# A change to a kernel

A Trainium2 kernel in raw Bass. Each change is traced through the code before it is run; then its result is given, and at the end why.

## The inputs

From the reference program:

~~~python
D_MODEL = 1024
BATCH = 1
SEQ = 256
DEPTH = 1
MOBA_HEADS = 8
MOBA_HEAD_DIM = 128
MOBA_WIDTH = MOBA_HEADS * MOBA_HEAD_DIM
MOBA_BLOCK = 256
MOBA_TOPK = 3
MOBA_QUERY_CHUNK = 64
DN_HEADS = 8
DN_KEY_DIM = 128
DN_VALUE_DIM = 128
DN_QK = DN_HEADS * DN_KEY_DIM
DN_V = DN_HEADS * DN_VALUE_DIM
DN_CONV = 4
DN_CHUNK = 64
IN_SIZES = (MOBA_WIDTH, MOBA_WIDTH, MOBA_WIDTH, DN_QK, DN_QK, DN_V, DN_V, DN_HEADS, DN_HEADS, D_MODEL, D_MODEL)
IN_WIDTH = sum(IN_SIZES)
N_EXPERTS = 64
N_GROUPS = 8
TOPK_GROUPS = 4
TOP_K = 8
EXPERT_DIM = 256
SHARED_DIM = 256
ROUTED_SCALE = 2.5
DISPATCH_BLOCK = 128
LN_EPS = 1e-5
RMS_EPS = 1e-6
L2_EPS = 1e-6
DEEPNORM_ALPHA = (2 * DEPTH) ** 0.25
DEEPNORM_BETA = (8 * DEPTH) ** -0.25
kernel_name = "moba_gdn_gated_merge_moe_deepnorm"
_drawn_inputs = setup_inputs
def setup_inputs(seed: int = 0) -> dict:
    key = jax.random.key(seed)
    ks = jax.random.split(key, 24)
    def nrm(k, shape, scale):
        return jax.random.normal(k, shape, jnp.float32) * scale
    dt = jnp.exp(jax.random.uniform(ks[4], (DEPTH, DN_HEADS), jnp.float32, math.log(1e-3), math.log(1e-1)))
    return {
        "x": nrm(ks[0], (BATCH, SEQ, D_MODEL), 1.0),
        "w_in": nrm(ks[1], (DEPTH, D_MODEL, IN_WIDTH), D_MODEL ** -0.5),
        "dn_conv_w": nrm(ks[2], (DEPTH, DN_CONV, 2 * DN_QK + DN_V), DN_CONV ** -0.5),
        "dn_a_log": jnp.log(jax.random.uniform(ks[3], (DEPTH, DN_HEADS), jnp.float32, 1.0, 16.0)),
        "dn_dt_bias": jnp.log(jnp.expm1(dt)),
        "dn_norm_w": 1.0 + nrm(ks[5], (DEPTH, DN_VALUE_DIM), 0.02),
        "w_branch_a": nrm(ks[6], (DEPTH, MOBA_WIDTH, D_MODEL), MOBA_WIDTH ** -0.5),
        "w_branch_b": nrm(ks[7], (DEPTH, DN_V, D_MODEL), DN_V ** -0.5),
        "w_out": nrm(ks[8], (DEPTH, D_MODEL, D_MODEL), D_MODEL ** -0.5 * DEEPNORM_BETA),
        "ln1_g": 1.0 + nrm(ks[9], (DEPTH, D_MODEL), 0.02),
        "ln1_b": nrm(ks[10], (DEPTH, D_MODEL), 0.02),
        "w_router": nrm(ks[11], (DEPTH, D_MODEL, N_EXPERTS), D_MODEL ** -0.5),
        "router_bias": nrm(ks[12], (DEPTH, N_EXPERTS), 0.01),
        "w_gate_e": nrm(ks[13], (DEPTH, N_EXPERTS, D_MODEL, EXPERT_DIM), D_MODEL ** -0.5),
        "w_up_e": nrm(ks[14], (DEPTH, N_EXPERTS, D_MODEL, EXPERT_DIM), D_MODEL ** -0.5),
        "w_down_e": nrm(ks[15], (DEPTH, N_EXPERTS, EXPERT_DIM, D_MODEL), EXPERT_DIM ** -0.5 * DEEPNORM_BETA),
        "w_gate_s": nrm(ks[16], (DEPTH, D_MODEL, SHARED_DIM), D_MODEL ** -0.5),
        "w_up_s": nrm(ks[17], (DEPTH, D_MODEL, SHARED_DIM), D_MODEL ** -0.5),
        "w_down_s": nrm(ks[18], (DEPTH, SHARED_DIM, D_MODEL), SHARED_DIM ** -0.5 * DEEPNORM_BETA),
        "ln2_g": 1.0 + nrm(ks[19], (DEPTH, D_MODEL), 0.02),
        "ln2_b": nrm(ks[20], (DEPTH, D_MODEL), 0.02),
    }
def setup_inputs(seed=0):
    import zlib
    import numpy as np
    out = dict(_drawn_inputs(seed))
    spreads = {}
    factors = {'dn_norm_w': 2.895, 'ln2_g': 2.837, 'ln2_b': 2.949}
    for name, (base, spread) in spreads.items():
        noise = np.random.default_rng([zlib.crc32(name.encode()), seed]).standard_normal(out[name].shape)
        drawn = base * np.exp(spread * noise) if base else spread * noise
        out[name] = __import__('jax').numpy.asarray(drawn.astype(out[name].dtype))
    for name, factor in factors.items():
        out[name] = (out[name] * factor).astype(out[name].dtype)
    return out
~~~

## The kernel

This version passes the check below. Parts that the changes do not touch are left out, as marked.

~~~python
from contextlib import ExitStack
import numpy as np
import concourse.bass as bass
from concourse import mybir
F32 = mybir.dt.float32
F32R = mybir.dt.float32r
I32 = mybir.dt.int32
BF16 = mybir.dt.bfloat16
ALU = mybir.AluOpType
ACT = mybir.ActivationFunctionType
AX = mybir.AxisListType
P = 128
D = 1024
T = 256
TT = T // P
KC = D // P
H = 8
DH = 128
NE = 64
FE = 256
# ... lines 21 to 29 left out
QK_SCALE = DH ** -0.5
# ... lines 31 to 67 left out
        self.engine, self.semaphore = engine, semaphore
        self.count, self.trip = 0, None
    def did(self, instruction):
        instruction.then_inc(self.semaphore, 1)
        self.count += 1
    def settle(self):
        value = self.count
        if self.trip is not None:
            value = self.trip[0] * self.trip[1] + self.count
        self.engine.wait_ge(self.semaphore, value)
    def then(self, instruction):
        self.did(instruction)
        self.settle()
    def enter(self, i, per):
        self.trip, self.start = (i, per), self.count
    def leave(self, trips):
        per = self.trip[1]
        assert self.count - self.start == per, (self.count - self.start, per)
        self.count, self.trip = self.start + trips * per, None
# ... lines 87 to 92 left out
def build(nc, ctx, x, w_in, dn_conv_w, dn_a_log, dn_dt_bias, dn_norm_w, w_branch_a, w_branch_b, w_out, ln1_g, ln1_b,
          w_router, router_bias, w_gate_e, w_up_e, w_down_e, w_gate_s, w_up_s, w_down_s, ln2_g, ln2_b, table, out):
    def sem(name):
        return ctx.enter_context(nc.semaphore(name))
    place = {}
    def at(name, shape, offset, dtype=F32):
        t = nc.alloc_sbuf_tensor_at(name, shape, dtype, offset=offset)
        place[name] = offset + -(-int(np.prod(shape[1:])) * (2 if dtype == BF16 else 4) // 32) * 32
        return t
    SLOT = 2048
    RING = 16512
    MIXW = RING + 12 * SLOT * 4
# ... lines 105 to 116 stand in the diff
    vb = at("vb", [P, TT, H, DH], place["kd0"])
# ... lines 118 to 124 stand in the diff
    v_nat = at("v_nat", [P, TT, DH], place["qkT"])
    score = at("score", [P, 3, P], place["v_nat"])
# ... lines 127 to 136 stand in the diff
    normw = at("normw", [P, 1], place["alog"])
# ... lines 138 to 146 left out
    smx = at("smx", [P, 8], place["nbeg"])
    eps_l2 = at("eps_l2", [P, 1], place["smx"])
    eps_rms = at("eps_rms", [P, 1], place["eps_l2"])
# ... lines 150 to 156 stand in the diff
    assert END <= nc.sbuf_usable_end, (END, nc.sbuf_usable_end)
    L = at("L", [P, TT, H, P], RING + 6 * SLOT * 4)
# ... lines 159 to 173 left out
    def c(name, n=None):
        a = const[:, CONST[name][0]:CONST[name][1]]
        return a if n is None else a.rearrange("p (n c) -> p n c", n=n)
    ident = c("ident")
    bank = [ctx.enter_context(nc.psum_tensor(f"bank{i}", [P, 512], F32)) for i in range(8)]
# ... lines 179 to 185 stand in the diff
    proj_done = sem("proj_done")
    conv_step, act_done = sem("conv_step"), sem("act_done")
    v_turned, vb_done = sem("v_turned"), sem("vb_done")
    sq_done, sumsq_done, norm_act, norm_set = sem("sq_done"), sem("sumsq_done"), sem("norm_act"), sem("norm_set")
    pair_done, pair_set, kd_set = sem("pair_done"), sem("pair_set"), sem("kd_set")
    masked, lm_turned = sem("masked"), sem("lm_turned")
# ... lines 192 to 199 stand in the diff
    rout_in, shared_in, ln2_in = sem("rout_in"), [sem("gate_s_in"), sem("up_s_in"), sem("down_s_in")], sem("ln2_in")
    exp_in = [sem(f"exp_in{n}") for n in range(12)]
    x1_turned, x1T_vec, x1T_act = sem("x1_turned"), sem("x1T_vec"), sem("x1T_act")
    x1hi_set, x1lo_set = sem("x1hi_set"), sem("x1lo_set")
    log_done, logT_set, log_turned, sco_set = sem("log_done"), sem("logT_set"), sem("log_turned"), sem("sco_set")
# ... lines 205 to 213 left out
    wa_v = w_branch_a[0].rearrange("(k p) n -> p k n", p=P)
    wb_v = w_branch_b[0].rearrange("(k p) n -> p k n", p=P)
    wo_v = w_out[0].rearrange("(k p) n -> p k n", p=P)
    PAIRS, BATCH = NE // 2, 4
    x1r = at("x1r", [P, TT, 2, KC, P], place["const"], F32R)
    yr = at("yr", [P, 2, D], place["x1r"], F32R)
# ... lines 220 to 225 stand in the diff
    xg = [xg0, xg1]
    pick = at("pick", [P, TT, BATCH * SLOTS], TEMP, F32R)
# ... lines 228 to 236 left out
    w_gu_s = at("w_gu_s", [P, 2, KC, FE], MIXW)
# ... lines 238 to 251 left out
    wsum = at("wsum", [P, TT], place["top"])
# ... lines 253 to 267 stand in the diff
    PASSES = T // SLOTS
    block = ctx.enter_context(nc.Block())
    @block.sync
    def _(sp):
# ... lines 272 to 274 left out
        sp.dma_start(conv_rows[:], dn_conv_w[0].rearrange("j (c p) -> (j c) p", p=P)).then_inc(early_in, 16)
        sp.dma_start(dtb[:], dn_dt_bias[0:1, :].to_broadcast([P, H])).then_inc(vec_in, 16)
# ... lines 277 to 327 stand in the diff
        with sp.If(sp.value_load(most_i[0:1, 0:1], min_val=0, max_val=T) > SLOTS):
            with sp.Fori(1, PASSES) as q:
# ... lines 330 to 332 left out
        sp.dma_start(out[0].rearrange("(t p) d -> p t d", p=P), x_nat[:]).then_inc(out_sent, 16)
        sp.wait_ge(out_sent, 16)
    @block.tensor
    def _(pe):
# ... lines 337 to 343 stand in the diff
        pe.wait_ge(x_in, 16)
        pe.wait_ge(early_in, 48)
        for b in range(4):
            for n in range(4):
                k, t = 2 * b + n // 2, n % 2
# ... lines 349 to 356 stand in the diff
        pe.wait_ge(ab_set, 1)
# ... lines 358 to 361 left out
        pe.wait_ge(gate_vec, GATE_G)
# ... lines 363 to 385 stand in the diff
                for n in range(3):
# ... lines 387 to 463 left out
        for n in range(4):
            pe.wait_ge(rms_act, n + 1)
# ... lines 466 to 517 stand in the diff
            last.then_inc(x1_turned, 1)
# ... lines 519 to 637 left out
    def _(act):
        A = nc.scalar.activation
        act.sem_inc(act_done, 4)
        act.sem_inc(vb_done, 2)
# ... lines 642 to 654 stand in the diff
        s.then(A(g_e[:, :, 0:H], g_abs[:], ACT.Exp, scale=-1.0))
        act.wait_ge(const_set, 6)
# ... lines 657 to 662 stand in the diff
        for n in range(TT * H):
            act.wait_ge(wide_done, n // 4 + 1)
            A(edist[:, n], bank[n // 4][:, (n % 4) * P:(n % 4 + 1) * P], ACT.Abs,
              bias=ngc[:, n:n + 1]).then_inc(dist_done, 1)
# ... lines 667 to 669 left out
        A(edist[:], edist[:], ACT.Exp, scale=-1.0).then_inc(dist_done, 1)
        nc.scalar.preload_act_table_set("silu_and_others")
        act.wait_ge(gate_vec, GATE_ALL)
        with act.Fori(0, H // 2) as i:
# ... lines 674 to 686 stand in the diff
                    A(vb[:, t, bass.ds(h, 1)].rearrange("p a c -> p (a c)"), bank[6][:, t * P:(t + 1) * P], ACT.Copy,
                      scale=beta[:, t, bass.ds(h, 1)]).then_inc(vb_done, 1)
        nc.scalar.preload_act_table_set("natural_log_exp_and_others")
        act.wait_ge(act_done, 4 + 4 * H)
        with act.Fori(0, H // 2) as i:
# ... lines 692 to 700 left out
            for b in range(2):
                h = i * 2 + b
                act.wait_ge(pair_done, h + 3)
                A(kd0[:, bass.ds(h, 1)].rearrange("p a c -> p (a c)"), bank[4 + b][:, 0:P], ACT.Copy,
                  scale=e_last[:, bass.ds(h, 1)]).then_inc(kd_set, 1)
# ... lines 706 to 727 left out
        def pair(t, n):
            return t[:, 2 * n:2 * n + 2].rearrange("p h t -> p (h t)")
        for n in range(4):
            A(pair(osq, n), pair(oT, n), ACT.Square).then_inc(rms_act, 1)
        for n in range(4):
            act.wait_ge(rms_mm, n + 1)
            A(pair(osq, n), bank[4 + n][:], ACT.Ln, scale=1.0 / DH, bias=eps_rms[:]).then_inc(rms_act, 1)
# ... lines 735 to 769 stand in the diff
            A(moment[:, t, 1:2], moment[:, t, 1:2], ACT.Ln, bias=eps_ln[:]).then_inc(ln_act, 1)
            act.wait_ge(ln_act, 2 * t + 1)
            A(moment[:, t, 1:2], moment[:, t, 1:2], ACT.Exp, scale=-0.5).then_inc(ln_act, 1)
# ... lines 773 to 790 left out
        def expert_pass(q):
# ... lines 792 to 794 left out
            with act.Fori(0, NE // 8) as i:
                for m in range(4):
# ... lines 797 to 808 left out
                    for s in range(2):
                        A(yr[:, 0, s * 512:(s + 1) * 512], bank[1 + s][:], ACT.Copy,
                          scale=wslot[:, b:b + 1]).then_inc(yhi_set, 1)
# ... lines 812 to 816 left out
        for t in range(TT):
            act.wait_ge(ln2_vec, 8 * t + 5)
# ... lines 819 to 839 stand in the diff
        v.tensor_copy(conv_w[:], bank[4][:, 0:96]).then_inc(xT_vec, 1)
        dve.wait_ge(ab_done, 1)
        v.tensor_copy(abT[:], bank[5][0:16, 0:T]).then_inc(ab_set, 1)
# ... lines 843 to 851 left out
        s.then(v.scalar_tensor_tensor(decay_g[:], g_u[:], -1.0, alog[:].unsqueeze(1).to_broadcast(per_head),
                                      ALU.mult, ALU.mult))
        assert s.count == GATE_G
# ... lines 855 to 860 stand in the diff
# ... lines 861 to 863 left out
        assert s.count == GATE_CUM
# ... lines 865 to 870 stand in the diff
                                     c("tri").unsqueeze(1).to_broadcast(wide), ALU.mult, ALU.mult))
# ... lines 872 to 878 stand in the diff
            s.enter(i, 24)
            for b in range(2):
                h = i * 2 + b
                for n, first in enumerate((8, 0, 16)):
                    def tap(j):
                        return conv_w[:, bass.ds(h + (j * 24 + first), 1)]
                    dve.wait_ge(proj_done, h * 4 + (n + 1))
                    dve.wait_ge(act_done, h * 4 + (n + 1))
                    s.then(v.tensor_scalar(acc[:, n], bank[n][:, 0:T], tap(3), None, ALU.mult))
                    for d in range(1, 4):
# ... lines 889 to 894 stand in the diff
# ... lines 895 to 956 left out
        def pair(t, n):
            return t[:, 2 * n:2 * n + 2].rearrange("p h t -> p (h t)")
        for n in range(4):
            dve.wait_ge(rms_act, 9 + n)
            v.tensor_tensor(pair(oT, n), pair(oT, n), pair(osq, n), ALU.mult).then_inc(rms_vec, 1)
        for n in range(4):
# ... lines 963 to 1006 stand in the diff
# ... lines 1007 to 1014 left out
                s.then(v.tensor_scalar(x_nat[:, t], x_nat[:, t], moment[:, t, 0:1], moment[:, t, 1:2],
                                       ALU.subtract, ALU.mult))
# ... lines 1017 to 1023 stand in the diff
# ... lines 1024 to 1145 left out
~~~

## The check

Each version is built for the chip and then run in the instruction-level simulator with its race detector on. The run must end, and the outputs must be finite and agree with the reference within bounds. A version can fail by a data race, a semaphore race, a deadlock, NaN or inf, wrong values, a read of memory that it has not written, or a refusal by the build. The simulator fills memory that was never written with NaN and refuses most reads of bytes that still belong to an earlier tile. The race detector takes semaphore waits and drains, with what follows from them, as order. Queue order serves between TensorE's matmuls and transposes, except in the row-tile case below; on another engine it does not order a compute instruction's write after an earlier compute instruction's read, whatever the distance. It also counts as data races, when nothing orders them, two engines on one PSUM bank and 32-partition quadrant, reads included; two matmuls from different row tiles of one tiling mode into one bank and quadrant; and two Pool instructions in which different Q7 cores both read or both write the same 16 partitions, the cores being counted from each operand's start partition. A wait on an engine's compute instruction covers its earlier compute instructions. Most reads of SBUF or PSUM bytes last written under another tensor's name are refused, padding included.

## Change 1, to the kernel above

~~~diff
--- before.py
+++ after.py
@@ -105,12 +105,16 @@
     REST = MIXW + 32768
     ring = at("ring", [P, 12, SLOT], RING)
     mixw = at("mixw", [P, 2, 4, KC, P], MIXW)
+    xhi = at("xhi", [P, KC, T], RING, F32R)
+    xlo = at("xlo", [P, KC, T], place["xhi"], F32R)
+    whi = at("whi", [P, 4, KC, P], place["xlo"], F32R)
+    wlo = at("wlo", [P, 4, KC, P], place["whi"], F32R)
     x_nat = at("x_nat", [P, TT, D], REST)
     xT = at("xT", [P, KC, T], place["x_nat"])
     const = at("const", [P, NCONST], place["xT"])
     sga = at("sga", [P, KC, T], place["const"])
-    yaT = at("yaT", [P, H, T], place["sga"])
-    szT = at("szT", [P, H, T], place["yaT"])
+    yahi = at("yahi", [P, H, T], place["sga"], F32R)
+    szT = at("szT", [P, H, T], place["yahi"])
     kT1 = at("kT1", [P, H, P], place["szT"])
     qd1 = at("qd1", [P, H, P], place["kT1"])
     kd0 = at("kd0", [P, H, P], place["qd1"])
@@ -118,7 +122,7 @@
     TEMP = place["vb"]
     acc = at("acc", [P, 3, T], TEMP)
     v_act = at("v_act", [P, T], place["acc"])
-    conv_rows = at("conv_rows", [96, P], RING)
+    conv_rows = at("conv_rows", [96, P], place["szT"])
     w_ab = at("w_ab", [P, KC, 16], place["conv_rows"])
     kn = at("kn", [P, 2, 2 * T], TEMP)
     qkT = at("qkT", [P, 2, T], TEMP)
@@ -127,10 +131,17 @@
     prob = at("prob", [P, 3, P], place["score"])
     probT = at("probT", [P, 3, P], place["prob"])
     gtmp = at("gtmp", [P, 2, T], place["probT"])
-    merged = at("merged", [P, 2, T], place["v_nat"])
+    vT = at("vT", [P, T], place["probT"] + T * 4)
+    merged = at("merged", [P, T], TEMP)
+    mhi = at("mhi", [P, 2, T], place["merged"], F32R)
+    mlo = at("mlo", [P, 2, T], place["mhi"], F32R)
+    assert place["mlo"] <= place["probT"]
     SMALL = max(place["v_act"], place["gtmp"])
     conv_w = at("conv_w", [P, 96], SMALL)
     abT = at("abT", [16, T], place["w_ab"])
+    szhi = at("szhi", [P, H, T], place["x_nat"], F32R)
+    szlo = at("szlo", [P, H, T], place["kd0"], F32R)
+    yalo = at("yalo", [P, H, T], RING + 11 * SLOT * 4, F32R)
     ab = at("ab", [P, TT, 16], place["conv_w"])
     dtb = at("dtb", [P, H], place["ab"])
     alog = at("alog", [P, H], place["dtb"])
@@ -150,7 +161,6 @@
     one = at("one", [P, 1], place["eps_rms"])
     eps_ln = at("eps_ln", [P, 1], place["one"])
     ones = at("ones", [P, P], place["eps_ln"])
-    zeros = at("zeros", [P, 512], place["kd0"], BF16)
     stats = at("stats", [P, TT, 2, 6], place["ones"])
     moment = at("moment", [P, TT, 2], place["stats"])
     END = place["moment"]
@@ -179,7 +189,8 @@
     x_in, early_in, vec_in, ln1_in = sem("x_in"), sem("early_in"), sem("vec_in"), sem("ln1_in")
     mix_in = [[sem(f"mix_in{b}{k}") for k in range(4)] for b in range(2)]
     const_set = sem("const_set")
-    x_turned, xT_vec, xT_act = sem("x_turned"), sem("xT_vec"), sem("xT_act")
+    x_turned, xT_vec, xhi_set, xlo_set = sem("x_turned"), sem("xT_vec"), sem("xhi_set"), sem("xlo_set")
+    whi_set, wlo_set = sem("whi_set"), [sem("wlo_even_set"), sem("wlo_odd_set")]
     ab_done, ab_set = sem("ab_done"), sem("ab_set")
     gate_vec, gate_act = sem("gate_vec"), sem("gate_act")
     cum_done, wide_done, dist_done = sem("cum_done"), sem("wide_done"), sem("dist_done")
@@ -192,8 +203,12 @@
     inv_mm, inv_act, inv_vec = sem("inv_mm"), sem("inv_act"), sem("inv_vec")
     scan_mm, scan_act, scan_vec = sem("scan_mm"), sem("scan_act"), sem("scan_vec")
     rms_act, rms_vec, rms_mm = sem("rms_act"), sem("rms_vec"), sem("rms_mm")
-    att_act, att_mm, att_vec = sem("att_act"), sem("att_mm"), sem("att_vec")
-    mer_act, mer_vec = sem("mer_act"), sem("mer_vec")
+    score_done, att_vec = sem("score_done"), sem("att_vec")
+    vT_turned, p_turned, pv_done = sem("vT_turned"), sem("p_turned"), sem("pv_done")
+    qk_set, vT_set, exp_set, ga_set = sem("qk_set"), sem("vT_set"), sem("exp_set"), sem("ga_set")
+    v_set, probT_set, yahi_set, yalo_set = sem("v_set"), sem("probT_set"), sem("yahi_set"), sem("yalo_set")
+    szhi_set, szlo_set = sem("szhi_set"), sem("szlo_set")
+    gb_set, mer_vec, mhi_set, mlo_set = sem("gb_set"), sem("mer_vec"), sem("mhi_set"), sem("mlo_set")
     ln_act, ln_vec = sem("ln_act"), sem("ln_vec")
     out_sent = sem("out_sent")
     load_turn = sem("load_turn")
@@ -220,6 +235,7 @@
     xg0 = at("xg0", [P, 2, KC, P], place["szT"])
     w_rout = at("w_rout", [P, KC, NE], place["qd1"])
     r_bias = at("r_bias", [P, NE], place["w_rout"])
+    zeros = at("zeros", [P, 512], place["r_bias"], BF16)
     pos = at("pos", [P, TT, NE + 2 * BATCH], place["r_bias"])
     wgt = at("wgt", [P, TT, NE + 2 * BATCH], place["pos"])
     xg1 = at("xg1", [P, 2, KC, P], place["kd0"])
@@ -253,15 +269,19 @@
     most = at("most", [P, 1], place["wsum"])
     most_i = at("most_i", [P, 1], SMALL, I32)
     ln1v = at("ln1v", [P, 2, D], place["szT"])
-    def tiles_of(phase, h):
+    def tile_of(phase, h, k):
         def w(name):
             return w_in_v[:, :, bass.ds(COL[name] + h * P, P)]
         if phase == 0:
-            return [w("kb"), w("qb"), w("vb"), w("z")]
+            return w(("kb", "qb", "vb", "z")[k])
         if phase == 1:
-            return [w("qa"), w("ka"), w("va"), w("ga")]
-        return [w("gb"), wb_v[:, :, bass.ds(h * P, P)], wa_v[:, :, bass.ds(h * P, P)],
-                wo_v[:, bass.ds(h, 1), :].rearrange("p a (k c) -> p (a k) c", k=KC)]
+            return w(("qa", "ka", "va", "ga")[k])
+        if k == 0:
+            return w("gb")
+        if k == 1:
+            before = 0 if isinstance(h, int) and h == 0 else h - 1
+            return wo_v[:, bass.ds(before, 1), :].rearrange("p a (k c) -> p (a k) c", k=KC)
+        return (wb_v if k == 2 else wa_v)[:, :, bass.ds(h * P, P)]
     GATE_G, GATE_WIDE, GATE_CUM, GATE_ALL = 5, 6, 11, 14
     DIST_BANKS, SCAN_MM, LN_VEC = 18, 12, 16
     ROUT_SEL, ROUT_MOST = 32, 37
@@ -277,51 +297,58 @@
         sp.dma_start(alog[:], dn_a_log[0:1, :].to_broadcast([P, H])).then_inc(vec_in, 16)
         sp.dma_start(normw[:], dn_norm_w[0].rearrange("(p a) -> p a", a=1)).then_inc(vec_in, 16)
         def load(phase, i, b):
-            for k, src in enumerate(tiles_of(phase, i * 2 + b)):
-                sp.dma_start(mixw[:, b, k], src).then_inc(mix_in[b][k], 16)
+            for k in range(4):
+                sp.dma_start(mixw[:, b, k], tile_of(phase, i * 2 + b, k)).then_inc(mix_in[b][k], 16)
+        def load_freed(phase, i, b):
+            for w in wlo_set:
+                sp.wait_ge(w, i * 4 + (16 * phase + 2 * b - 2))
+            sp.sem_inc(load_turn, 1)
+            load(phase, i, b)
         for b in range(2):
             load(0, 0, b)
-        def load_weights(names, pair, b):
-            for n in names:
-                w = (w_gate_e, w_up_e, w_down_e)[n]
-                for a in range(2):
-                    src = w[0, bass.ds(pair * 2 + a, 1)].rearrange("a (p k) n -> p (a k n)", p=P)
-                    sp.dma_start(ring[:, 6 * b + 3 * a + n], src).then_inc(exp_in[6 * b + 3 * a + n], 16)
+        def load_expert(pair, b, parts):
+            for n in parts:
+                w = (w_gate_e, w_up_e, w_down_e)[n % 3]
+                src = w[0, bass.ds(pair * 2 + n // 3, 1)].rearrange("a (p k) n -> p (a k n)", p=P)
+                sp.dma_start(ring[:, 6 * b + n], src).then_inc(exp_in[6 * b + n], 16)
         for phase in range(3):
-            with sp.Fori(1 if phase == 0 else 0, H // 2) as i:
+            if phase > 0:
                 for b in range(2):
-                    sp.wait_ge(proj_done, (i * 2 + (phase * H + b - 1)) * 4)
-                    sp.sem_inc(load_turn, 1)
-                    load(phase, i, b)
-            if phase == 0:
-                sp.wait_ge(ab_set, 1)
-                sp.wait_ge(xT_vec, 3)
-                sp.wait_ge(gate_vec, 1)
-                load_weights(range(3), 0, 0)
+                    load_freed(phase, 0, b)
+            if phase == 1:
                 sp.wait_ge(scan_mm, SCAN_MM)
                 sp.dma_start(ln1v[:, 0], ln1_g[0:1, :].to_broadcast([P, D])).then_inc(ln1_in, 16)
                 sp.dma_start(ln1v[:, 1], ln1_b[0:1, :].to_broadcast([P, D])).then_inc(ln1_in, 16)
+            with sp.Fori(1, H // 2) as i:
+                for b in range(2):
+                    load_freed(phase, i, b)
             if phase == 1:
                 sp.wait_ge(rms_vec, 8)
-                load_weights(range(3), 1, 1)
+                load_expert(1, 1, range(5))
                 sp.dma_start(w_rout[:], w_router[0].rearrange("(k p) n -> p k n", p=P)).then_inc(rout_in, 16)
                 sp.dma_start(r_bias[:], router_bias[0:1, :].to_broadcast([P, NE])).then_inc(rout_in, 16)
-        sp.wait_ge(proj_done, 4 * (3 * H - 1))
-        sp.dma_start(w_gu_s[:, 0], w_gate_s[0].rearrange("(k p) n -> p k n", p=P)).then_inc(shared_in[0], 16)
-        sp.dma_start(w_gu_s[:, 1], w_up_s[0].rearrange("(k p) n -> p k n", p=P)).then_inc(shared_in[1], 16)
-        sp.wait_ge(proj_done, 4 * 3 * H)
+        sp.wait_ge(wlo_set[1], 2 * (3 * H - 1))
+        sp.dma_start(mixw[:, 0, 1], tile_of(2, H, 1)).then_inc(mix_in[0][1], 16)
+        sp.wait_ge(wlo_set[0], 2 * 3 * H)
+        sp.wait_ge(wlo_set[1], 2 * 3 * H)
         sp.dma_start(w_d_s[:], w_down_s[0].rearrange("(c p) n -> p c n", p=P)).then_inc(shared_in[2], 16)
         sp.dma_start(ln2v[:, 0], ln2_g[0:1, :].to_broadcast([P, D])).then_inc(ln2_in, 16)
         sp.dma_start(ln2v[:, 1], ln2_b[0:1, :].to_broadcast([P, D])).then_inc(ln2_in, 16)
+        sp.dma_start(w_gu_s[:, 1], w_up_s[0].rearrange("(k p) n -> p k n", p=P)).then_inc(shared_in[1], 16)
+        sp.wait_ge(wlo_set[1], 2 * 3 * H + 1)
+        sp.dma_start(w_gu_s[:, 0], w_gate_s[0].rearrange("(k p) n -> p k n", p=P)).then_inc(shared_in[0], 16)
+        sp.wait_ge(proj_done, 4 * 3 * H + 1)
+        load_expert(0, 0, range(6))
+        load_expert(1, 1, (5,))
         def stream(first_pair, i):
             for b in range(2):
                 j = first_pair + i * 2 + b
                 sp.wait_ge(gu_done, j)
                 sp.sem_inc(load_turn, 1)
-                load_weights((0, 1), i * 2 + b, b)
+                load_expert(i * 2 + b, b, (0, 1, 3, 4))
                 sp.wait_ge(down_done, j - 1)
                 sp.sem_inc(load_turn, 1)
-                load_weights((2,), i * 2 + b, b)
+                load_expert(i * 2 + b, b, (2, 5))
         with sp.Fori(1, PAIRS // 2) as i:
             stream(0, i)
         sp.wait_ge(rout_step, ROUT_MOST)
@@ -337,7 +364,6 @@
         mm, tr = nc.tensor.matmul, nc.tensor.transpose
         pe.sem_inc(v_turned, 1)
         pe.sem_inc(pair_done, 2)
-        pe.sem_inc(att_mm, 3)
         pe.sem_inc(gu_done, 1)
         pe.sem_inc(scat_done, 1)
         pe.sem_inc(inv_mm, 12)
@@ -349,8 +375,7 @@
                 last = tr(bank[b][:, n * P:(n + 1) * P], x_nat[:, t, k * P:(k + 1) * P], ident)
             last.then_inc(x_turned, 1)
         tr(bank[4][:, 0:96], conv_rows[:], ident[0:96, 0:96]).then_inc(x_turned, 1)
-        pe.wait_ge(xT_vec, 2)
-        pe.wait_ge(xT_act, 2)
+        pe.wait_ge(xT_vec, 4)
         for k in range(KC):
             last = mm(bank[5][0:16, 0:T], w_ab[:, k, :], xT[:, k, :], start=(k == 0), stop=(k == KC - 1))
         last.then_inc(ab_done, 1)
@@ -363,23 +388,28 @@
         flat_g = decay_g[:].rearrange("p t h -> p (t h)")
         mm(bank[7][:, 0:16], c("tri"), flat_g, start=True, stop=True)
         mm(bank[7][:, 16:32], ones[:], flat_g, start=True, stop=True).then_inc(cum_done, 1)
+        pe.wait_ge(xT_vec, 5)
         pe.wait_ge(gate_vec, GATE_WIDE)
         for n in range(TT * H):
             last = mm(bank[n // 4][:, (n % 4) * P:(n % 4 + 1) * P], g_wide[:, n], c("tri"), start=True, stop=True)
             if n % 4 == 3:
                 last.then_inc(wide_done, 1)
-        def project(phase, i, b, k, dst, rhs=xT, natural=False):
-            pe.wait_ge(mix_in[b][k], i * 16 + (phase * H // 2 + 1) * 16)
-            for t in range(TT if natural else 1):
-                for kc in range(KC):
-                    if natural:
-                        last = mm(dst[:, t * P:(t + 1) * P], rhs[:, kc, t * P:(t + 1) * P], mixw[:, b, k, kc],
-                                  start=(kc == 0), stop=(kc == KC - 1))
-                    else:
-                        last = mm(dst[:, 0:T], mixw[:, b, k, kc], rhs[:, kc, :],
-                                  start=(kc == 0), stop=(kc == KC - 1))
+        def split_in(phase, i, b, k):
+            pe.wait_ge(wlo_set[k % 2], i * 4 + (16 * phase + 2 * b + k // 2 + 1))
+        def three(dst, left, right, start, stop):
+            hi, lo = 0, 1
+            for n, (l, r) in enumerate(((hi, hi), (hi, lo), (lo, hi))):
+                last = mm(dst, left[l], right[r], start=start and n == 0, stop=stop and n == 2,
+                          skip_group_check=True)
+            return last
+        def project(phase, i, b, k, dst, rhs=(xhi, xlo)):
+            split_in(phase, i, b, k)
+            for kc in range(KC):
+                last = three(dst[:, 0:T], (whi[:, k, kc], wlo[:, k, kc]), (rhs[0][:, kc, :], rhs[1][:, kc, :]),
+                             kc == 0, kc == KC - 1)
             last.then_inc(proj_done, 1)
         pe.wait_ge(dist_done, DIST_BANKS)
+        pe.wait_ge(xlo_set, 4)
         with pe.Fori(0, H // 2) as i:
             for b in range(2):
                 h = i * 2 + b
@@ -466,52 +496,92 @@
             pe.wait_ge(scan_vec, 10 if n >= 2 else 2)
             mm(bank[4 + n][:], ones[:], osq[:, 2 * n:2 * n + 2].rearrange("p a t -> p (a t)"),
                start=True, stop=True).then_inc(rms_mm, 1)
+        def prob_turn(h):
+            pe.wait_ge(att_vec, h * 9 + 7)
+            for n in range(3):
+                last = tr(bank[5][:, n * P:(n + 1) * P], prob[:, n], ident)
+            last.then_inc(p_turned, 1)
+        def prob_value(h):
+            pe.wait_ge(probT_set, h + 1)
+            pe.wait_ge(v_set, h + 1)
+            if not (isinstance(h, int) and h == 0):
+                pe.wait_ge(yalo_set, h)
+            mm(bank[6][:, 0:P], v_nat[:, 0], probT[:, 0], start=True, stop=True)
+            mm(bank[6][:, P:T], v_nat[:, 0], probT[:, 1], start=True, stop=False)
+            mm(bank[6][:, P:T], v_nat[:, 1], probT[:, 2], start=False, stop=True).then_inc(pv_done, 1)
+        def attend(i, b, first=False):
+            h = i * 2 + b
+            if not first:
+                pe.wait_ge(qk_set, h * 2)
+            project(1, i, b, 0, bank[0])
+            if not first:
+                prob_turn(h - 1)
+            project(1, i, b, 1, bank[1])
+            if not first:
+                pe.wait_ge(vT_set, h)
+            project(1, i, b, 2, bank[2])
+            if not first:
+                prob_value(h - 1)
+            pe.wait_ge(qk_set, h * 2 + 2)
+            if not first:
+                pe.wait_ge(att_vec, h * 9 - 8)
+            mm(bank[4][:, 0:P], qkT[:, 0, 0:P], qkT[:, 1, 0:P], start=True, stop=True)
+            mm(bank[4][:, P:3 * P], qkT[:, 0, P:T], qkT[:, 1, :], start=True, stop=True).then_inc(score_done, 1)
+            if not first:
+                pe.wait_ge(ga_set, h)
+            project(1, i, b, 3, bank[3])
+            pe.wait_ge(vT_set, h + 1)
+            for t in range(TT):
+                last = tr(bank[7][:, t * P:(t + 1) * P], vT[:, t * P:(t + 1) * P], ident)
+            last.then_inc(vT_turned, 1)
         pe.wait_ge(scan_vec, 12)
         pe.wait_ge(rms_act, 8)
-        with pe.Fori(0, H // 2) as i:
-            for b in range(2):
-                h = i * 2 + b
-                pe.wait_ge(att_act, h * 8 + 8)
-                project(1, i, b, 0, bank[0])
-                project(1, i, b, 1, bank[1])
-                project(1, i, b, 2, bank[2], natural=True)
-                pe.wait_ge(att_act, h * 8 + 10)
-                pe.wait_ge(att_vec, h * 9 + 1)
-                mm(bank[4][:, 0:P], qkT[:, 0, 0:P], qkT[:, 1, 0:P], start=True, stop=True)
-                mm(bank[4][:, P:3 * P], qkT[:, 0, P:T], qkT[:, 1, :], start=True, stop=True).then_inc(att_mm, 1)
-                project(1, i, b, 3, bank[3])
-                pe.wait_ge(att_vec, h * 9 + 16)
-                for n in range(3):
-                    last = tr(bank[5][:, n * P:(n + 1) * P], prob[:, n], ident)
-                last.then_inc(att_mm, 1)
-                pe.wait_ge(att_act, h * 8 + 15)
-                mm(bank[6][:, 0:P], v_nat[:, 0], probT[:, 0], start=True, stop=True)
-                mm(bank[6][:, P:T], v_nat[:, 0], probT[:, 1], start=True, stop=False)
-                mm(bank[6][:, P:T], v_nat[:, 1], probT[:, 2], start=False, stop=True).then_inc(att_mm, 1)
-        pe.wait_ge(att_act, 8 + 8 * H)
-        pe.wait_ge(rms_vec, 8)
+        attend(0, 0, first=True)
+        attend(0, 1)
+        with pe.Fori(1, H // 2) as i:
+            for b in range(2):
+                attend(i, b)
+        prob_turn(H - 1)
+        prob_value(H - 1)
+        def project_out(b):
+            wide = [w[:, 1].rearrange("p k c -> p (k c)") for w in (whi, wlo)]
+            for t in range(TT):
+                for s in range(2):
+                    last = three(bank[4 + 2 * t + s][:], [m[:, b, t * P:(t + 1) * P] for m in (mhi, mlo)],
+                                 [w[:, s * 512:(s + 1) * 512] for w in wide], False, False)
+            last.then_inc(proj_done, 1)
+        def merge(i, b, first=False):
+            h = i * 2 + b
+            if not first:
+                pe.wait_ge(gb_set, h)
+            project(2, i, b, 0, bank[0])
+            split_in(2, i, b, 1)
+            if first:
+                for n in range(4):
+                    last = mm(bank[4 + n][:], zeros[:, 0:P], zeros[:], start=True, stop=False, skip_group_check=True)
+                last.then_inc(proj_done, 1)
+            else:
+                pe.wait_ge(mlo_set, h)
+                project_out(1 - b)
+                pe.wait_ge(mer_vec, h * 5)
+            project(2, i, b, 2, bank[1], rhs=(szhi, szlo))
+            project(2, i, b, 3, bank[2], rhs=(yahi, yalo))
+        pe.wait_ge(vT_set, H)
+        pe.wait_ge(yalo_set, H)
+        pe.wait_ge(v_set, H)
+        pe.wait_ge(probT_set, H)
+        pe.wait_ge(szlo_set, 4)
         pe.wait_ge(const_set, 7)
-        for n in range(4):
-            mm(bank[4 + n][:], zeros[:, 0:P], zeros[:], start=True, stop=False, skip_group_check=True)
-        with pe.Fori(0, H // 2) as i:
-            for b in range(2):
-                h = i * 2 + b
-                pe.wait_ge(mer_act, h + 1)
-                project(2, i, b, 0, bank[0])
-                pe.wait_ge(mer_vec, h * 5 + 3)
-                project(2, i, b, 1, bank[1], rhs=szT)
-                pe.wait_ge(mer_vec, h * 5 + 5)
-                project(2, i, b, 2, bank[2], rhs=yaT)
-                pe.wait_ge(mer_vec, h * 5 + 10)
-                pe.wait_ge(mix_in[b][3], i * 16 + (H + 1) * 16)
-                wide = mixw[:, b, 3].rearrange("p k c -> p (k c)")
-                for t in range(TT):
-                    for s in range(2):
-                        last = mm(bank[4 + 2 * t + s][:], merged[:, b, t * P:(t + 1) * P],
-                                  wide[:, s * 512:(s + 1) * 512], start=False, stop=False, skip_group_check=True)
-                last.then_inc(proj_done, 1)
+        merge(0, 0, first=True)
+        merge(0, 1)
+        with pe.Fori(1, H // 2) as i:
+            for b in range(2):
+                merge(i, b)
+        pe.wait_ge(wlo_set[1], 2 * 3 * H + 1)
+        pe.wait_ge(mlo_set, H)
+        project_out(1)
         for b in range(4):
-            pe.wait_ge(ln_vec, LN_VEC if b == 0 else LN_VEC)
+            pe.wait_ge(ln_vec, LN_VEC)
             for n in range(4):
                 k, t = 2 * b + n // 2, n % 2
                 last = tr(bank[b][:, n * P:(n + 1) * P], x_nat[:, t, k * P:(k + 1) * P], ident)
@@ -642,13 +712,18 @@
         act.sem_inc(norm_act, 4)
         act.sem_inc(kd_set, 2)
         act.sem_inc(inv_act, 8)
-        act.sem_inc(att_act, 8)
-        act.sem_inc(mer_act, 1)
         act.sem_inc(hidT_set, 1)
         nc.scalar.preload_act_table_set("natural_log_exp_and_others")
-        for b in (1, 3):
-            act.wait_ge(x_turned, b + 1)
-            A(xT[:, 2 * b:2 * b + 2].rearrange("p k t -> p (k t)"), bank[b][:], ACT.Copy).then_inc(xT_act, 1)
+        for b in range(4):
+            act.wait_ge(xT_vec, b + 1)
+            A(xhi[:, 2 * b:2 * b + 2], xT[:, 2 * b:2 * b + 2], ACT.Copy).then_inc(xhi_set, 1)
+        def split_first(b, value, k):
+            act.wait_ge(mix_in[b][k], value)
+            A(whi[:, k].rearrange("p k c -> p (k c)"), mixw[:, b, k].rearrange("p k c -> p (k c)"),
+              ACT.Copy).then_inc(whi_set, 1)
+        def split_next(phase, i, b, k):
+            act.wait_ge(proj_done, i * 8 + (4 * (H * phase + b) + k + 1))
+            split_first(1 - b, i * 16 + 16 * (H // 2 * phase + 1 + b), k)
         act.wait_ge(vec_in, 48)
         act.wait_ge(gate_vec, 3)
         s = Steps(act, gate_act)
@@ -657,6 +732,8 @@
         s.did(A(g_e[:, :, 0:H], g_e[:, :, 0:H], ACT.Ln, bias=one[:]))
         s.did(A(alog[:], alog[:], ACT.Exp))
         s.did(A(g_e[:, :, H:16], ab[:, :, H:16], ACT.Exp, scale=-1.0))
+        for k in range(4):
+            split_first(0, 16, k)
         act.wait_ge(gate_vec, GATE_CUM)
         s.did(A(e_last[:], e_last[:], ACT.Exp))
         s.did(A(nbeg[:], gcl[:, 0], ACT.Exp))
@@ -674,13 +751,15 @@
             for b in range(2):
                 h = i * 2 + b
                 for n in range(2):
+                    split_next(0, i, b, n)
                     act.wait_ge(conv_step, h * 12 + (12 + 4 * (n + 1)))
                     A(kq[:, bass.ds(h, 1), n * T:(n + 1) * T].rearrange("p a t -> p (a t)"), acc[:, n],
                       ACT.Silu).then_inc(act_done, 1)
+                split_next(0, i, b, 2)
                 act.wait_ge(conv_step, h * 12 + 24)
                 act.wait_ge(v_turned, h + 1)
                 A(v_act[:], acc[:, 2], ACT.Silu).then_inc(act_done, 1)
-                act.wait_ge(proj_done, h * 4 + 4)
+                split_next(0, i, b, 3)
                 A(szT[:, bass.ds(h, 1)].rearrange("p a t -> p (a t)"), bank[3][:, 0:T], ACT.Silu).then_inc(act_done, 1)
                 act.wait_ge(v_turned, h + 2)
                 for t in range(TT):
@@ -735,35 +814,69 @@
         act.wait_ge(rms_act, 8)
         for n in range(4):
             A(pair(osq, n), pair(osq, n), ACT.Exp, scale=-0.5).then_inc(rms_act, 1)
+        for n in range(4):
+            act.wait_ge(rms_vec, n + 5)
+            A(pair(szhi, n), pair(szT, n), ACT.Copy).then_inc(szhi_set, 1)
+        def prob_out(h):
+            if not (isinstance(h, int) and h == 0):
+                act.wait_ge(pv_done, h)
+            act.wait_ge(p_turned, h + 1)
+            A(probT[:].rearrange("p a c -> p (a c)"), bank[5][:, 0:3 * P], ACT.Copy).then_inc(probT_set, 1)
+        def value_out(h):
+            act.wait_ge(pv_done, h + 1)
+            A(yahi[:, bass.ds(h, 1)].rearrange("p a t -> p (a t)"), bank[6][:, 0:T], ACT.Copy).then_inc(yahi_set, 1)
+        def attend(i, b, first=False):
+            h = i * 2 + b
+            for n in range(2):
+                split_next(1, i, b, n)
+                if n == 0 and not first:
+                    act.wait_ge(score_done, h)
+                A(qkT[:, n], bank[n][:, 0:T], ACT.Copy).then_inc(qk_set, 1)
+            if not first:
+                prob_out(h - 1)
+            split_next(1, i, b, 2)
+            if not first:
+                act.wait_ge(vT_turned, h)
+            A(vT[:], bank[2][:, 0:T], ACT.Copy).then_inc(vT_set, 1)
+            if not first:
+                value_out(h - 1)
+            act.wait_ge(att_vec, h * 9 + 4)
+            A(prob[:, 0], score[:, 0], ACT.Exp, bias=smx[:, 2:3], accum_out=smx[:, 4:5]).then_inc(exp_set, 1)
+            A(prob[:, 1:3].rearrange("p a c -> p (a c)"), score[:, 1:3].rearrange("p a c -> p (a c)"), ACT.Exp,
+              bias=smx[:, 3:4], accum_out=smx[:, 5:6]).then_inc(exp_set, 1)
+            split_next(1, i, b, 3)
+            if not first:
+                act.wait_ge(att_vec, h * 9)
+            A(gtmp[:, 0], bank[3][:, 0:T], ACT.Exp, scale=-1.0).then_inc(ga_set, 1)
+            act.wait_ge(vT_turned, h + 1)
+            A(v_nat[:].rearrange("p t c -> p (t c)"), bank[7][:, 0:T], ACT.Copy).then_inc(v_set, 1)
         nc.scalar.preload_act_table_set("exp_and_others")
-        with act.Fori(0, H // 2) as i:
-            for b in range(2):
-                h = i * 2 + b
-                act.wait_ge(att_mm, h * 3 + 1)
-                for n in range(2):
-                    act.wait_ge(proj_done, h * 4 + (4 * H + 1 + n))
-                    A(qkT[:, n], bank[n][:, 0:T], ACT.Copy).then_inc(att_act, 1)
-                act.wait_ge(att_mm, h * 3 + 3)
-                act.wait_ge(proj_done, h * 4 + (4 * H + 3))
-                A(v_nat[:].rearrange("p t c -> p (t c)"), bank[2][:, 0:T], ACT.Copy).then_inc(att_act, 1)
-                act.wait_ge(att_vec, h * 9 + 13)
-                A(prob[:, 0], score[:, 0], ACT.Exp, bias=smx[:, 2:3], accum_out=smx[:, 4:5]).then_inc(att_act, 1)
-                A(prob[:, 1:3].rearrange("p a c -> p (a c)"), score[:, 1:3].rearrange("p a c -> p (a c)"), ACT.Exp,
-                  bias=smx[:, 3:4], accum_out=smx[:, 5:6]).then_inc(att_act, 1)
-                act.wait_ge(proj_done, h * 4 + (4 * H + 4))
-                act.wait_ge(att_vec, h * 9 + 9)
-                A(gtmp[:, 0], bank[3][:, 0:T], ACT.Exp, scale=-1.0).then_inc(att_act, 1)
-                act.wait_ge(att_mm, h * 3 + 5)
-                A(probT[:].rearrange("p a c -> p (a c)"), bank[5][:, 0:3 * P], ACT.Copy).then_inc(att_act, 1)
-                act.wait_ge(att_mm, h * 3 + 6)
-                A(yaT[:, bass.ds(h, 1)].rearrange("p a t -> p (a t)"), bank[6][:, 0:T], ACT.Copy).then_inc(att_act, 1)
-        act.wait_ge(att_vec, 9 + 9 * H)
-        with act.Fori(0, H // 2) as i:
-            for b in range(2):
-                h = i * 2 + b
-                act.wait_ge(proj_done, h * 4 + (8 * H + 1))
-                act.wait_ge(mer_vec, h * 5 + 3)
-                A(gtmp[:, 0], bank[0][:, 0:T], ACT.Exp, scale=-1.0).then_inc(mer_act, 1)
+        attend(0, 0, first=True)
+        attend(0, 1)
+        with act.Fori(1, H // 2) as i:
+            for b in range(2):
+                attend(i, b)
+        prob_out(H - 1)
+        value_out(H - 1)
+        def merge(i, b, tiles=range(4)):
+            h = i * 2 + b
+            act.wait_ge(proj_done, i * 8 + (4 * (2 * H + b) + 1))
+            if isinstance(h, int) and h == 0:
+                act.wait_ge(att_vec, 9 * H)
+            else:
+                act.wait_ge(mer_vec, h * 5 - 2)
+            A(gtmp[:, 0], bank[0][:, 0:T], ACT.Exp, scale=-1.0).then_inc(gb_set, 1)
+            for k in tiles:
+                split_next(2, i, b, k)
+            act.wait_ge(mer_vec, h * 5 + 5)
+            A(mhi[:, b], merged[:], ACT.Copy).then_inc(mhi_set, 1)
+        for b in range(2):
+            merge(0, b)
+        with act.Fori(1, H // 2 - 1) as i:
+            for b in range(2):
+                merge(i, b)
+        merge(H // 2 - 1, 0)
+        merge(H // 2 - 1, 1, tiles=(1,))
         nc.scalar.preload_act_table_set("natural_log_exp_and_others")
         for t in range(TT):
             act.wait_ge(ln_vec, 8 * t + 5)
@@ -819,21 +932,30 @@
             A(moment[:, t, 1:2], moment[:, t, 1:2], ACT.Ln, bias=eps_ln[:]).then_inc(ln2_act, 1)
             act.wait_ge(ln2_act, 2 * t + 1)
             A(moment[:, t, 1:2], moment[:, t, 1:2], ACT.Exp, scale=-0.5).then_inc(ln2_act, 1)
+    @block.gpsimd
+    def _(pool):
+        def split_second(b, value, k):
+            pool.wait_ge(whi_set, value)
+            nc.gpsimd.tensor_tensor(wlo[:, k], mixw[:, b, k], whi[:, k].bitcast(F32), ALU.subtract).then_inc(
+                wlo_set[1], 1)
+        with pool.Fori(0, 3 * H // 2) as i:
+            for b in range(2):
+                for k in (1, 3):
+                    split_second(b, i * 8 + (4 * b + k + 1), k)
+        split_second(0, 4 * 3 * H + 1, 1)
     @block.vector
     def _(dve):
         v = nc.vector
         dve.sem_inc(conv_step, 12)
         dve.sem_inc(norm_set, 2)
         dve.sem_inc(pair_set, 12)
-        dve.sem_inc(att_vec, 9)
-        dve.sem_inc(mer_vec, 5)
         dve.sem_inc(hid_set, 1)
         dve.sem_inc(ylo_set, 2)
         dve.sem_inc(drop_set, 2)
         for t, value in ((ones[:], 1.0), (one[:], 1.0), (eps_l2[:], L2_EPS), (eps_rms[:], RMS_EPS),
                          (eps_ln[:], LN_EPS), (smx[:], 0.0)):
             v.memset(t, value).then_inc(const_set, 1)
-        for b in (0, 2):
+        for b in range(4):
             dve.wait_ge(x_turned, b + 1)
             v.tensor_copy(xT[:, 2 * b:2 * b + 2].rearrange("p k t -> p (k t)"), bank[b][:]).then_inc(xT_vec, 1)
         dve.wait_ge(x_turned, 5)
@@ -855,6 +977,11 @@
         s.did(v.tensor_copy(g_wide[:], decay_g[:].rearrange("p t h -> p (t h)").unsqueeze(2).to_broadcast(
             [P, TT * H, P])))
         assert s.count == GATE_WIDE
+        for b in range(4):
+            dve.wait_ge(xhi_set, b + 1)
+            dve.wait_ge(xT_vec, b + 1)
+            part = slice(2 * b, 2 * b + 2)
+            v.tensor_tensor(xlo[:, part], xT[:, part], xhi[:, part].bitcast(F32), ALU.subtract).then_inc(xlo_set, 1)
         s.then(v.tensor_scalar(beta[:], g_e[:, :, H:16], 1.0, None, ALU.add))
         s.then(v.reciprocal(beta[:], beta[:]))
         dve.wait_ge(cum_done, 1)
@@ -865,6 +992,13 @@
         dve.wait_ge(gate_act, 6)
         s.did(v.scalar_tensor_tensor(nbeg[:], nbeg[:], -1.0, beta[:].rearrange("p t h -> p (t h)"),
                                      ALU.mult, ALU.mult))
+        def split_second(b, value, k):
+            dve.wait_ge(whi_set, value)
+            v.tensor_tensor(wlo[:, k], mixw[:, b, k], whi[:, k].bitcast(F32), ALU.subtract).then_inc(wlo_set[0], 1)
+        def split_next(phase, i, b, k):
+            split_second(1 - b, i * 8 + (4 * (H * phase + b + 1) + k + 1), k)
+        for k in (0, 2):
+            split_second(0, k + 1, k)
         dve.wait_ge(dist_done, 19)
         wide = [P, TT * H, P]
         s.did(v.scalar_tensor_tensor(AT[:].rearrange("p t h c -> p (t h) c"), edist[:], QK_SCALE,
@@ -872,7 +1006,7 @@
         s.did(v.tensor_tensor(L[:].rearrange("p t h c -> p (t h) c"), edist[:],
                               c("strict").unsqueeze(1).to_broadcast(wide), ALU.mult))
         assert s.count == GATE_ALL
-        dve.wait_ge(xT_vec, 3)
+        dve.wait_ge(xT_vec, 5)
         s = Steps(dve, conv_step)
         s.count = 12
         with dve.Fori(0, H // 2) as i:
@@ -889,6 +1023,8 @@
                         f = s.then if d < 3 else s.did
                         f(v.scalar_tensor_tensor(acc[:, n, d:T], bank[n][:, 0:T - d], tap(3 - d), acc[:, n, d:T],
                                                  ALU.mult, ALU.add))
+                    if n != 1:
+                        split_next(0, i, b, n)
             s.leave(H // 2)
         def row(t, h):
             return t[:, bass.ds(h, 1)].rearrange("p a c -> p (a c)")
@@ -963,44 +1099,71 @@
             dve.wait_ge(rms_vec, n + 1)
             v.scalar_tensor_tensor(pair(szT, n), pair(oT, n), normw[:], pair(szT, n), ALU.mult,
                                    ALU.mult).then_inc(rms_vec, 1)
+        for n in range(4):
+            dve.wait_ge(szhi_set, n + 1)
+            v.tensor_tensor(pair(szlo, n), pair(szT, n), pair(szhi, n).bitcast(F32), ALU.subtract).then_inc(szlo_set, 1)
         s = Steps(dve, att_vec)
-        s.count = 9
-        with dve.Fori(0, H // 2) as i:
-            s.enter(i, 18)
-            for b in range(2):
-                h = i * 2 + b
-                dve.wait_ge(att_mm, h * 3 + 4)
-                dve.wait_ge(att_act, h * 8 + 5)
-                s.then(v.scalar_tensor_tensor(score[:].rearrange("p a c -> p (a c)"), bank[4][:, 0:3 * P], QK_SCALE,
-                                              c("causal"), ALU.mult, ALU.add))
-                s.did(v.tensor_reduce(smx[:, 0:1], score[:, 0], AX.X, ALU.max))
-                s.then(v.tensor_reduce(smx[:, 1:2], score[:, 1:3].rearrange("p a c -> p (a c)"), AX.X, ALU.max))
-                s.did(v.tensor_scalar(smx[:, 2:4], smx[:, 0:2], -1.0, None, ALU.mult))
-                dve.wait_ge(att_act, h * 8 + 13)
-                s.then(v.reciprocal(smx[:, 6:8], smx[:, 4:6]))
-                s.did(v.tensor_scalar(prob[:, 0], prob[:, 0], smx[:, 6:7], None, ALU.mult))
-                flat = prob[:, 1:3].rearrange("p a c -> p (a c)")
-                s.did(v.tensor_scalar(flat, flat, smx[:, 7:8], None, ALU.mult))
-                dve.wait_ge(att_act, h * 8 + 14)
-                s.then(v.tensor_scalar(gtmp[:, 0], gtmp[:, 0], 1.0, None, ALU.add))
-                s.did(v.reciprocal(row(sga, h), gtmp[:, 0]))
-            s.leave(H // 2)
+        def value_low(h):
+            dve.wait_ge(yahi_set, h + 1)
+            v.tensor_tensor(row(yalo, h), bank[6][:, 0:T], row(yahi, h).bitcast(F32), ALU.subtract).then_inc(
+                yalo_set, 1)
+        def attend(i, b, first=False):
+            h = i * 2 + b
+            split_next(1, i, b, 0)
+            if not first:
+                value_low(h - 1)
+            dve.wait_ge(score_done, h + 1)
+            s.then(v.scalar_tensor_tensor(score[:].rearrange("p a c -> p (a c)"), bank[4][:, 0:3 * P], QK_SCALE,
+                                          c("causal"), ALU.mult, ALU.add))
+            s.did(v.tensor_reduce(smx[:, 0:1], score[:, 0], AX.X, ALU.max))
+            s.then(v.tensor_reduce(smx[:, 1:2], score[:, 1:3].rearrange("p a c -> p (a c)"), AX.X, ALU.max))
+            s.did(v.tensor_scalar(smx[:, 2:4], smx[:, 0:2], -1.0, None, ALU.mult))
+            split_next(1, i, b, 2)
+            dve.wait_ge(exp_set, h * 2 + 2)
+            s.then(v.reciprocal(smx[:, 6:8], smx[:, 4:6]))
+            s.did(v.tensor_scalar(prob[:, 0], prob[:, 0], smx[:, 6:7], None, ALU.mult))
+            flat = prob[:, 1:3].rearrange("p a c -> p (a c)")
+            s.did(v.tensor_scalar(flat, flat, smx[:, 7:8], None, ALU.mult))
+            dve.wait_ge(ga_set, h + 1)
+            s.then(v.tensor_scalar(gtmp[:, 0], gtmp[:, 0], 1.0, None, ALU.add))
+            s.did(v.reciprocal(row(sga, h), gtmp[:, 0]))
+        attend(0, 0, first=True)
+        attend(0, 1)
+        with dve.Fori(1, H // 2) as i:
+            s.enter(i - 1, 18)
+            for b in range(2):
+                attend(i, b)
+            s.leave(H // 2 - 1)
+        value_low(H - 1)
+        s.settle()
         s2 = Steps(dve, mer_vec)
-        s2.count = 5
-        s.settle()
-        with dve.Fori(0, H // 2) as i:
-            s2.enter(i, 10)
-            for b in range(2):
-                h = i * 2 + b
-                dve.wait_ge(mer_act, h + 2)
-                s2.then(v.tensor_scalar(gtmp[:, 0], gtmp[:, 0], 1.0, None, ALU.add))
-                s2.then(v.reciprocal(gtmp[:, 0], gtmp[:, 0]))
-                dve.wait_ge(proj_done, h * 4 + (8 * H + 2))
-                s2.did(v.tensor_tensor(gtmp[:, 1], bank[1][:, 0:T], gtmp[:, 0], ALU.mult))
-                dve.wait_ge(proj_done, h * 4 + (8 * H + 3))
-                s2.then(v.tensor_tensor(merged[:, b], bank[2][:, 0:T], row(sga, h), ALU.mult))
-                s2.did(v.tensor_tensor(merged[:, b], merged[:, b], gtmp[:, 1], ALU.add))
-            s2.leave(H // 2)
+        def merge(i, b, last=False):
+            h = i * 2 + b
+            dve.wait_ge(gb_set, h + 1)
+            s2.then(v.tensor_scalar(gtmp[:, 0], gtmp[:, 0], 1.0, None, ALU.add))
+            s2.then(v.reciprocal(gtmp[:, 0], gtmp[:, 0]))
+            if not last:
+                split_next(2, i, b, 0)
+            dve.wait_ge(proj_done, i * 8 + (4 * (2 * H + b) + 3))
+            s2.did(v.tensor_tensor(gtmp[:, 1], bank[1][:, 0:T], gtmp[:, 0], ALU.mult))
+            if not last:
+                split_next(2, i, b, 2)
+            dve.wait_ge(proj_done, i * 8 + (4 * (2 * H + b) + 4))
+            if not (isinstance(h, int) and h == 0):
+                dve.wait_ge(mlo_set, h)
+            s2.then(v.tensor_tensor(merged[:], bank[2][:, 0:T], row(sga, h), ALU.mult))
+            s2.did(v.tensor_tensor(merged[:], merged[:], gtmp[:, 1], ALU.add))
+            dve.wait_ge(mhi_set, h + 1)
+            v.tensor_tensor(mlo[:, b], merged[:], mhi[:, b].bitcast(F32), ALU.subtract).then_inc(mlo_set, 1)
+        for b in range(2):
+            merge(0, b)
+        with dve.Fori(1, H // 2 - 1) as i:
+            s2.enter(i - 1, 10)
+            for b in range(2):
+                merge(i, b)
+            s2.leave(H // 2 - 2)
+        merge(H // 2 - 1, 0)
+        merge(H // 2 - 1, 1, last=True)
         def layer_norm(done, act_sem, gb):
             s = Steps(dve, done)
             for t in range(TT):
@@ -1017,7 +1180,7 @@
                 s.then(v.tensor_tensor(x_nat[:, t], x_nat[:, t], gb[:, 0], ALU.mult))
                 s.then(v.tensor_tensor(x_nat[:, t], x_nat[:, t], gb[:, 1], ALU.add))
             assert s.count == LN_VEC
-        dve.wait_ge(proj_done, 12 * H)
+        dve.wait_ge(proj_done, 12 * H + 1)
         dve.wait_ge(ln1_in, 32)
         layer_norm(ln_vec, ln_act, ln1v)
         for b in (0, 2):
~~~

### Trace

1. Hunks in order.
- Layout: `xhi`, `xlo`, `whi`, `wlo` (F32R) at RING. `yaT` becomes `yahi`. `conv_rows`, `w_ab`, `abT` move to `place["szT"]`. `vT` lies over `gtmp[:,1]`. `merged`, `mhi`, `mlo` start at TEMP. `szhi` lies over xT, `szlo` over vb, `yalo` in ring slot 11, and `zeros` after `r_bias`.
- Semaphores: `xhi_set`, `xlo_set`, `whi_set`, `wlo_set[2]`; finer ones replace `att_*` and `mer_act`.
- SP: `tile_of`, `load_freed`, `load_expert`; w_out is shifted by one head.
- PE: `split_in`, `three`, pipelined `attend` and `merge`, late `project_out`.
- ACT: high parts into `whi`. Pool: odd `wlo`. DVE: even `wlo`, all xT copies, low parts, LN wait 97.

2. Bytes. `xhi` 8192, `xlo` 8192, `whi` 16384 and `wlo` 16384 total 49152, exactly six 8192-byte slots, ending at `L`'s offset `RING + 6 * SLOT * 4`. `load_expert(1, 1, range(5))` fills slots 6 to 10. `yalo` is 8*256*4 = 8192 and fills slot 11. Slots 0 to 5 and 11 load after `proj_done >= 4*3*H+1`, the last projection. Disjoint until dead.

3. TEMP offsets: qkT 0-2048, v_nat to 3072, score to 4608, prob to 6144, probT to 7680, gtmp to 9728. `merged` 0-1024, `mhi` to 3072, `mlo` to 5120; the assert holds. `vT` is 8704-9728, and `attend` uses only `gtmp[:,0]`. conv_rows 512 + w_ab 512 + abT 1024 sit inside kT1's 4096. `w_rout` 2048 + `r_bias` 256 + `zeros` 1024 = 3328 fit in kd0's 4096.

4. Does the memset of `zeros` now hit a live kd0? That memset (`const_set` 7) is in omitted lines, as are the scan's reads. It was formerly placed over vb, so it had to follow vb's use; whether kd0 is dead by then cannot be read. No printed line shows a conflict. `w_rout`, in the same kd0 bytes, is loaded after `rms_vec` 8. Left as residual risk.

5. x split. DVE copies banks 0-3 to xT (`xT_vec` 1-4), with conv_w as 5. ACT waits `xT_vec, b + 1`, writes xhi; DVE waits `xhi_set, b + 1` and its own `xT_vec`. PE reads `w_ab` products after `xT_vec` 4 and projects after `xlo_set` 4. ACT's xhi copies precede its gate waits, so no cycle.

6. Weight split counts. `whi_set` rises four per head in k order: four initial, then `split_next`. Pool waits `i*8 + 4*b + k + 1`: head 0 gives 2 and 4, head 1 gives 6 and 8, head 23 gives 94 and 96, final 97. DVE's `split_next` at phase 0, i=3, b=1, k=0 waits 24+8+1 = 33, head 8's first. `wlo_set[0]` ends at 2+2*23 = 48, `wlo_set[1]` at 49. PE's `split_in(2,0,0,0)` waits 33 on `wlo_set[0]`, the 17th head's first part. All agree.

7. Is single-buffered `whi[:, k]` overwritten while read? ACT first waits `proj_done`, i*8+4*(H*phase+b)+k+1, PE's projection of the same k. PE had waited for `wlo_set`, so the DVE or Pool read is over too. `wlo` is rewritten only after that `whi_set`. For merge head 0, k=1, the dummy tile is never multiplied, but PE still does `split_in(2, i, b, 1)` before the zero matmuls' increment. Closed.

8. mixw reload. `load_freed(0,1,0)` waits 2 on both semaphores: head 0 split. `load_freed(1,0,0)` waits 14: heads 0 to 6, the last being buffer 0. The extra tile waits `wlo_set[1] >= 46`: heads 0 to 22, buffer 0 again. `mix_in[0][1]` reaches 13*16 = 208, and ACT's last split waits 48+16*(8+1+1) = 208. `w_gu_s[:,1]` covers k=2,3 of buffer 0 after 48/48; `w_gu_s[:,0]` covers k=0,1 after 49. Each `mix_in[b][k]` has one DMA outstanding, since a reload follows a consumer's wait.

9. Could SP deadlock at the phase edge? ACT at phase 0 head 7 needs `load(1,0,0)`. That needs head 6 split, which happens during head 5, and SP has no scan wait before it. The later `scan_mm` wait precedes only loads for phase 1 head 2 onward, and PE starts phase 1 after the scan. No cycle.

10. `attend` on PE, head h=3. Bank 0/1: `qk_set` 6. `prob_turn(2)`: `att_vec` 25 = 18+7, prob scaled. Bank 2: `vT_set` 3. `prob_value(2)`: `probT_set` 3, `v_set` 3, `yalo_set` 2, the last clearing bank 6 of both ACT's and DVE's reads. Bank 4: `att_vec` 19 = 18+1, the score read. Bank 3: `ga_set` 3. Bank 7: `v_set` 3 was already waited for. Bank 5's earlier reader was waited for in `prob_value(1)`. No bank is shared live.

11. The same head on ACT and DVE. qkT is written after `score_done` 3; probT after `pv_done` 2 and `p_turned` 3; vT after `vT_turned` 3; v_nat after `pv_done` 3. Exp waits `att_vec` 31 = 27+4. DVE gets `whi_set` for k=2 before needing exps, and ACT does that split before the exps. smx[:,6:8] is rewritten after `score_done` 4, which PE gives after `att_vec` 25: ordered after both scaling reads. Phase count: 18 before the loop, 3*18 inside, 72 = 9*H.

12. Draining. PE's `prob_value(7)` needs `yalo_set` 7, from DVE's `attend` 7; ACT then does `value_out(7)` and DVE `value_low(7)`. PE waits `yalo_set` 8, `v_set` 8, `probT_set` 8 before zeroing banks 4-7; bank 4's score read (64) is under `att_vec` 70. No wait looks ahead.

13. `merge`. At head 1, PE does gb, then waits `mlo_set` 1 and runs `project_out(0)` with w_out row 0, as `tile_of` uses h-1. Then `mer_vec` 5 frees banks 1 and 2. ACT rewrites gtmp[:,0] after `mer_vec` 3, the multiply that read it. ACT's four splits need only PE work of this head, then `mer_vec` 10, then mhi. DVE waits `mlo_set` h before rewriting merged, and `mhi_set` h+1 before mlo. Could mhi[:,b] still be read for head h-2? Its `project_out` is k=1 of head h-1, before the `proj_done` ACT waited for.

14. The tail. Head 7's ACT splits only k=1: `proj_done` 94 = 64+28+2. PE waits `wlo_set[1]` 49 and `mlo_set` 8, then `project_out(1)` uses row 7 with head 7. DVE's LN waits 97 = 3*32+1. `mer_vec` is 10+20+10 = 40.

15. Operand legality. Pool reads and writes only SBUF, all from partition 0, so each Q7 core keeps its own partitions. DVE's `value_low` has one PSUM input. F32R tiles are each written under their own names; high parts are re-read through `bitcast(F32)`. Copy works in any table set, by the Trainium skill's ScalarE page; Exp runs under `exp_and_others`. What F32R rounding Pool applies the Trainium skill does not say. The high part is subtracted as stored, so only lo*lo and a rounded low part are lost: small.

16. Other overlaps: szhi is written after `rms_vec` 5, long after xT's PE, ACT and DVE readers, which `xlo_set` precedes. The banks' start flags: the zero matmuls start banks 4-7 and every `project_out` matmul after has start False, while banks 0-2 are other banks. By the Trainium skill's PSUM page the bits cleared are per bank, so the running sum survives.

17. Weighing. No printed line fails. The riskiest new access is the rewrite of the single-buffered `whi[:, k]`, closed by `act.wait_ge(proj_done, ...)` in `split_next` together with PE's `split_in`. The unseen `zeros` memset over kd0 remains. The forecast is a pass.

Verdict before the run: it passes the check (chance of passing: 80 in 100).

### Result

The version passed the check.

## Why change 1 passed

A near version failed with a data race:

~~~text
PsumBankConflict: PSUM bank conflict (core 0): Activation READ(bank0) and the earlier DVE READ(bank0) both use PSUM bank 0, partitions 0-31, and nothing orders them: the earlier instruction is DVE instruction #7 and engine Activation is only synchronized with DVE instructions through #0.
Prior Instruction I-4158 : DVE TensorCopy wait:S[x_turned]>=1 out=[dt.float32@xT_56_set:[[2048, 128], [1, 512]]] in=[dt.float32@bank0_set:[[512, 128], [1, 512]]]  update:S[xT_vec]++1
[cut]
~~~

From that version to this one:

~~~diff
--- before.py
+++ after.py
@@ -316,11 +316,11 @@
                 for b in range(2):
                     load_freed(phase, 0, b)
+            if phase == 1:
+                sp.wait_ge(scan_mm, SCAN_MM)
+                sp.dma_start(ln1v[:, 0], ln1_g[0:1, :].to_broadcast([P, D])).then_inc(ln1_in, 16)
+                sp.dma_start(ln1v[:, 1], ln1_b[0:1, :].to_broadcast([P, D])).then_inc(ln1_in, 16)
             with sp.Fori(1, H // 2) as i:
                 for b in range(2):
                     load_freed(phase, i, b)
-            if phase == 0:
-                sp.wait_ge(scan_mm, SCAN_MM)
-                sp.dma_start(ln1v[:, 0], ln1_g[0:1, :].to_broadcast([P, D])).then_inc(ln1_in, 16)
-                sp.dma_start(ln1v[:, 1], ln1_b[0:1, :].to_broadcast([P, D])).then_inc(ln1_in, 16)
             if phase == 1:
                 sp.wait_ge(rms_vec, 8)
@@ -389,5 +389,4 @@
         mm(bank[7][:, 0:16], c("tri"), flat_g, start=True, stop=True)
         mm(bank[7][:, 16:32], ones[:], flat_g, start=True, stop=True).then_inc(cum_done, 1)
-        pe.wait_ge(xhi_set, 4)
         pe.wait_ge(xT_vec, 5)
         pe.wait_ge(gate_vec, GATE_WIDE)
@@ -559,5 +558,7 @@
             split_in(2, i, b, 1)
             if first:
-                pe.sem_inc(proj_done, 1)
+                for n in range(4):
+                    last = mm(bank[4 + n][:], zeros[:, 0:P], zeros[:], start=True, stop=False, skip_group_check=True)
+                last.then_inc(proj_done, 1)
             else:
                 pe.wait_ge(mlo_set, h)
@@ -572,6 +573,4 @@
         pe.wait_ge(szlo_set, 4)
         pe.wait_ge(const_set, 7)
-        for n in range(4):
-            mm(bank[4 + n][:], zeros[:, 0:P], zeros[:], start=True, stop=False, skip_group_check=True)
         merge(0, 0, first=True)
         merge(0, 1)
@@ -717,6 +716,6 @@
         nc.scalar.preload_act_table_set("natural_log_exp_and_others")
         for b in range(4):
-            act.wait_ge(x_turned, b + 1)
-            A(xhi[:, 2 * b:2 * b + 2].rearrange("p k t -> p (k t)"), bank[b][:], ACT.Copy).then_inc(xhi_set, 1)
+            act.wait_ge(xT_vec, b + 1)
+            A(xhi[:, 2 * b:2 * b + 2], xT[:, 2 * b:2 * b + 2], ACT.Copy).then_inc(xhi_set, 1)
         def split_first(b, value, k):
             act.wait_ge(mix_in[b][k], value)
~~~

The near version broke in the first split of x. The check and the Trainium skill's PSUM page both count two engines on one bank and 32-partition quadrant as a conflict, reads included. In the near version ACT waited `x_turned, b + 1` and copied `bank[b][:]` into `xhi`. DVE waited the same count for its copy of that bank into `xT`. Both reads needed only PE's transposes, so nothing ordered them. The message names this pair on bank 0: an Activation read against the DVE TensorCopy into `xT` that waits `S[x_turned]>=1`.

This version has `act.wait_ge(xT_vec, b + 1)` and reads `xT[:, 2 * b:2 * b + 2]`. DVE is the only reader of banks 0 to 3 there, and ACT reads SBUF that DVE has finished writing. DVE then takes `xlo` from `xT` and `xhi`, after `xhi_set` and `xT_vec`. The near version's `pe.wait_ge(xhi_set, 4)` before the wide matmuls could go, because ACT no longer reads the banks they overwrite; `pe.wait_ge(xT_vec, 5)` covers DVE's reads.

The later rewrites of `whi` hold too: ACT waits `proj_done` for the same tile, and PE had waited `wlo_set` before that projection.

On a chip. No chip run of this version is shown, and a pass in the simulator leaves that open.

The trace in hindsight. The forecast was right. Step 5 printed the deciding order but closed it only as "no cycle"; it never asked whether two engines read one bank, and step 17 ranked `whi` first.

False: step 1, "finer ones replace `att_*`": `att_vec` stays; `att_act` and `att_mm` go. Step 9, "precedes only loads for phase 1 head 2 onward": the `scan_mm` wait also precedes the two `ln1v` loads and everything SP issues later. Step 13, "need only PE work of this head": each split also waits `mix_in[b][k]`, a DMA that follows `wlo_set`. Step 16, "which `xlo_set` precedes": `xlo_set` comes after those readers of `xT`, since DVE raises it with its own last reads, after `ab_done` and `xhi_set`. None changes the outcome.

Step 4 rested on left-out lines; the pass settles, for the simulator, the `zeros` memset over `kd0` and the F32R rounding doubt of step 15.

To carry over. When a change gives a second engine its own copy of a PSUM result, check that the two reads of that bank and quadrant are ordered, or that the second engine reads the SBUF copy after the first engine's semaphore.
